# A change to a kernel

A Trainium2 kernel in raw Bass. Each change is traced through the code before it is run; then its result is given, and at the end why.

## The inputs

From the reference program:

~~~python
D_MODEL = 1024
BATCH = 1
SEQ = 256
DEPTH = 2
GRID_W = 64
CTX_LEN = 256
EPS = 1e-6
F32 = jnp.float32
MLA_HEADS = 4
MLA_Q_RANK = 256
MLA_KV_RANK = 128
MLA_NOPE = 64
MLA_ROPE = 32
MLA_V = 64
MLA_QK = MLA_NOPE + MLA_ROPE
Q_BLOCK = 128
ROPE_BASE = 10000.0
HG_HEADS = 4
HG_DK = 64
HG_DV = 64
ML_HEADS = 4
ML_DK = 64
ML_DV = 64
RT_HEADS = 4
RT_DK = 64
RT_DV = 64
CHUNK = 64
N_BRANCH = 4
BRANCH_W = 256
D_FF = 4 * D_MODEL
IN_SIZES = (
    MLA_Q_RANK, MLA_KV_RANK, MLA_ROPE,
    HG_HEADS * HG_DK, HG_HEADS * HG_DV, HG_HEADS * HG_DK, HG_HEADS * HG_DK, HG_HEADS * HG_DV,
    ML_HEADS * ML_DK, ML_HEADS * ML_DK, ML_HEADS * ML_DV, ML_HEADS * ML_DV, 4 * ML_HEADS,
    RT_HEADS * RT_DK, RT_HEADS * RT_DK, RT_HEADS * RT_DV, RT_HEADS * RT_DV,
    N_BRANCH * D_MODEL,
)
IN_WIDTH = sum(IN_SIZES)
kernel_name = 'hybrid_mla_hgrn2_mlstm_retention_dit'
~~~

The reference program's inputs, by name, type and shape:

~~~text
x: float32 [1, 256, 1024]
c: float32 [1, 1024]
ctx: float32 [1, 256, 1024]
c_ctx: float32 [1024]
w_mod: float32 [2, 1024, 6144]
b_mod: float32 [2, 6144]
norm1_g: float32 [2, 1024]
norm2_g: float32 [2, 1024]
w_in: float32 [2, 1024, 7856]
mla_qa_g: float32 [2, 256]
mla_kva_g: float32 [2, 128]
w_uq: float32 [2, 256, 384]
w_ukv: float32 [2, 128, 512]
mla_qn_g: float32 [2, 96]
mla_kn_g: float32 [2, 96]
hg_lb_raw: float32 [2, 256]
hg_norm_g: float32 [2, 64]
ml_gate_b: float32 [2, 16]
ml_norm_g: float32 [2, 64]
rt_decay_logit: float32 [2, 2, 4]
rt_norm_g: float32 [2, 64]
w_branch: float32 [2, 4, 256, 1024]
w_out: float32 [2, 1024, 1024]
w_ff1: float32 [2, 1024, 4096]
w_ff2: float32 [2, 4096, 1024]
~~~

## The kernel

This version passes the check below. Parts that the changes do not touch are left out, as marked.

~~~python
from contextlib import ExitStack
import concourse.bass as bass
from concourse import mybir
ALU = mybir.AluOpType
ACT = mybir.ActivationFunctionType
F32 = mybir.dt.float32
F32R = mybir.dt.float32r
BF16 = mybir.dt.bfloat16
U16 = mybir.dt.uint16
AX_X = mybir.AxisListType.X
P = 128
D = 1024
KD = D // P
# ... lines 14 to 26 left out
IN_COLS = {
    "ql": (0, 256), "kv": (256, 416),
    "hq": (416, 672), "hv": (672, 928), "hff": (928, 1184), "hfb": (1184, 1440), "hg": (1440, 1696),
# ... lines 30 to 43 left out
    def up(self, event):
        self.count += 1
        self.events[event] = self.count
        return self.sem, 1
    def at(self, event):
        return self.sem, self.reached.get(event, 1)
# ... lines 50 to 60 left out
def pack_of(key):
    _, l, b = key
# ... lines 63 to 67 left out
FIRST = 4
FIRST_TILES = [(name, j) for name in ("hff", "hfb") for j in range(2)]
# ... lines 70 to 73 left out
PARTED = [("in", n) for n in ("hff", "hfb", "hv", "hg", "mq", "mk", "mv", "mo", "rq", "rk", "rv", "rg")]
# ... lines 75 to 95 left out
def ff_product(l, f, j=1):
    kind, _, b, *half = ff_block(l, f)
# ... lines 98 to 100 left out
def weight_plan():
    plan = []
    for l in range(DEPTH):
        for n in ("hff", "hfb", "hq", "hv", "hg", "mq", "mk", "mv", "mo", "mg", "rq", "rk", "rv", "rg"):
# ... lines 105 to 124 left out
for _n, _w in (("ident", 128), ("ones", 128), ("upto", 128), ("from", 128), ("rotm", 128),
               ("rotr", 128), ("eps", 1), ("sel", 32), ("sel16", 16)):
# ... lines 127 to 130 left out
TB["pair"] = (1920, 1920 + 7 * 128)
NTB = 2816
NTR = 4 * 512 + 512
def build(nc, io, reached):
    with ExitStack() as ctx:
        def sb(name, cols, dt=F32):
            return ctx.enter_context(nc.sbuf_tensor(name, [P, cols], dt))
        signals = {}
        def signal(name):
            signals[name] = Signal(ctx.enter_context(nc.semaphore(name)), reached.get(name, {}))
            return signals[name]
        whi = [sb(f"whi{i}", KD * 256, F32R)[:, :] for i in range(2)]
        tf = sb("tf", NTF)
        tb = sb("tb", NTB, BF16)
        pair_mask = tb[:, TB["pair"][0]:TB["pair"][1]].bitcast(U16)
        par = sb("par", 2 * NPAR)
        SQ = sb("SQ", 2 * T)[:, :].rearrange("p (a t) -> p a t", a=2)
        RS = sb("RS", 2 * T)[:, :].rearrange("p (a t) -> p a t", a=2)
# ... lines 149 to 154 stand in the diff
        lden = sb("lden", 16)
        cs = sb("cs", KD * 2)
        wide = sb("wide", KD * 46)[:, :].rearrange("p (k c) -> p k c", k=KD)
        mrow = sb("mrow", 256)[:, :]
        modt = sb("modt", 2 * 96)
        coef = sb("coef", 2 * 32)
        lbt = sb("lbt", 16)
        small = sb("small", 256)
        sm = sb("sm", 64)
        with ExitStack() as shared:
            H, OUT, ACC, arena, X, ring = [shared.enter_context(nc.sbuf_tensor(name, [P, units * T], F32))
                                  for name, units in (("H", KD), ("OUT", 4), ("ACC", KD), ("arena", 45), ("X", KD),
                                                      ("ring", SLOTS * SLOT // T))]
        parts = ctx.enter_context(nc.sbuf_tensor("parts", [P, (3 * KD + 4 + 45 + SLOTS * SLOT // T) * T], F32R))
        X = X[:, :].rearrange("p (k t) -> p k t", k=KD)
        H = H[:, :].rearrange("p (k t) -> p k t", k=KD)
        ACC = ACC[:, :].rearrange("p (k t) -> p k t", k=KD)
        OUT = OUT[:, :].rearrange("p (n j t) -> p n j t", n=2, j=2)
# ... lines 173 to 175 left out
        def tab(name, rows=P):
            a, b = TF[name]
            return tf[0:rows, a:b]
# ... lines 179 to 185 left out
        modv = modt[:, :].rearrange("p (l m s) -> p l m s", l=2, m=48)
# ... lines 187 to 204 left out
        M_HI, M_LO = [part(i, KD).rearrange("p (k t) -> p k t", k=KD) for i in (0, 65)]
# ... lines 206 to 253 left out
        QL_SQ = [SQ[:, 1, :], RS[:, 0, :]]
# ... lines 255 to 267 left out
        s_first = [signal(f"first_modulation_loaded{i}") for i in range(2 * FIRST)]
# ... lines 269 to 273 left out
        s_sq = signal("squares")
        s_sum = signal("squares_summed")
        s_nrm = signal("normed")
# ... lines 277 to 339 left out
        for n, key in enumerate(plan):
            slot_count[n % SLOTS] += 16 * len(sources(key))
            ready.append(slot_count[n % SLOTS])
        def weights(pe, key, cols=None):
# ... lines 344 to 348 left out
        def read(eng, name):
            eng.wait_ge(*product.at(name))
            return bank_of(name)
        def freed(name, sig, event):
            new_frees[name] = (sig, event)
# ... lines 354 to 359 left out
        def _(pe):
            turn = [0]
            holder = {}
            def bank(name, fixed=None):
                b = ROTATING + fixed if fixed is not None else turn[0] % ROTATING
                turn[0] += fixed is None
                before = holder.get(b)
                if before is not None and frees:
                    sig, event = frees[before]
                    pe.wait_ge(*signals[sig].at(event))
                holder[b] = name
                new_banks[name] = b
                return PS[b]
            def dense(name, w, cols, rhs, kt, n, m=P):
                ps = bank(name)
# ... lines 375 to 378 left out
            def split(l, part):
                kind, c = part[0], 256
                if kind == "in":
                    a, b = IN_COLS[part[1]]
                    c = b - a
                return [w[:, 0:KD * c].rearrange("p (k c) -> p k c", k=KD) for w in (high_of(part), low_of(l, part))]
            def parted(key, l, part, j, x_hi, x_lo, n, first=None, m=P):
                w_hi, w_lo = split(l, part)
                ps = bank(key)
                c = slice(j * P, j * P + m)
                for k in range(KD):
# ... lines 390 to 393 left out
                    pe.matmul(ps[0:m, 0:n], w_hi[:, k, c], x_hi[:, k, 0:n], start=(k == 0), stop=False)
                    pe.matmul(ps[0:m, 0:n], w_hi[:, k, c], x_lo[:, k, 0:n], start=False, stop=False)
                    last = pe.matmul(ps[0:m, 0:n], w_lo[:, k, c], x_hi[:, k, 0:n], start=False, stop=(k == KD - 1))
                last.then_inc(*product.up(key))
            def value_step(l, name, j, k, ps):
                w_hi, w_lo = split(l, ("in", name))
                t = slice(j * P, (j + 1) * P)
                if j == 0 and k % 4 == 0:
                    pe.wait_ge(*s_ml.at(("w", l, ("in", name), k // 4)))
                pe.matmul(ps[:, 0:256], M_HI[:, k, t], w_hi[:, k, :], start=(k == 0), stop=False)
                pe.matmul(ps[:, 0:256], M_HI[:, k, t], w_lo[:, k, :], start=False, stop=False)
                last = pe.matmul(ps[:, 0:256], M_LO[:, k, t], w_hi[:, k, :], start=False, stop=(k == KD - 1))
                if k == KD - 1:
                    last.then_inc(*product.up((name, l, j)))
            def proj(l, name, j):
# ... lines 409 to 411 left out
                if name in VALUES:
                    ps = bank(key)
                    for k in range(KD):
                        value_step(l, name, j, k, ps)
                else:
                    parted(key, l, ("in", name), j, M_HI, M_LO,
                           nt if name in ("hq", "hg", "mq", "mo", "rq", "rg", "ql") else T,
                           m=32 if (name, j) == ("kv", 1) else P)
            def gate_products(l):
                new_last[("in", l, "mg")] = ("mgp", l)
                pe.wait_ge(*s_ml.at(("mg", l)))
                ps = bank(("mgp", l))
                for k in range(KD):
                    for x in (M_HI, M_LO):
                        last = pe.matmul(ps[0:32, :], MG_W[:, k, :], x[:, k, :], start=(k == 0 and x is M_HI),
                                         stop=(k == KD - 1 and x is M_LO))
                last.then_inc(*product.up(("mgp", l)))
            def gate_columns(l):
                pe.wait_ge(*s_pa.at(("mgc", l)))
                ps = bank(("mg", l, 0))
                for i in range(4):
                    last = pe.matmul(ps[:, i * 16:(i + 1) * 16], SG[0:32, 0, i * P:(i + 1) * P], tab("sel16", 32),
# ... lines 434 to 441 left out
            def modulation(key):
# ... lines 443 to 445 left out
                ps = bank(("mrow", pack), fixed=1) if i == 0 else PS[ROTATING + 1]
                modulate_rows(ps, w, i, i == 0, key == pack_end(pack)).then_inc(*product.up(key))
                new_last[key] = key
            def modulation_columns(pack):
                n = pack[2]
                pe.wait_ge(*s_row.at(("row", pack)))
                ps = bank(("mcol", pack))
                for j in range(2):
                    last = pe.matmul(ps[:, j * 2 * n:(j + 1) * 2 * n], mrow[:, j * P:(j + 1) * P], tab("sel")[:, 0:2 * n],
                                     start=True, stop=True)
                last.then_inc(*product.up(("mcol", pack)))
            def first_rows(i):
                if i == 0:
                    pe.wait_ge(*s_sil.at("wide"))
                ps = bank(("mrow", i), fixed=-2 + i % 2)
                for x in range(2):
                    pe.wait_ge(s_first[2 * i + x].sem, 16)
                    last = modulate_rows(ps, first_block(2 * i + x), x, x == 0, x == 1)
                last.then_inc(*product.up(("mrow", i)))
            def first_columns(i):
                pe.wait_ge(*s_row.at(("row", i)))
                ps = bank(("mcol", i), fixed=1)
                for j in range(2):
                    a = 256 * (i % 2) + j * P
                    last = pe.matmul(ps[:, 4 * j:4 * j + 4], SQ[:, 0, a:a + P], tab("sel")[:, 0:4], start=True, stop=True)
                last.then_inc(*product.up(("mcol", i)))
            def first_products(l):
                tiles = [(bank((name, l, j)), name, slice(j * P, (j + 1) * P)) for name, j in FIRST_TILES]
                if l == 0:
                    first_columns(0)
                    first_rows(1)
                for k in range(KD):
                    pe.wait_ge(*s_h.at(("h", l, 0, k)))
                    for ps, name, c in tiles:
                        w_hi, w_lo = split(l, ("in", name))
                        if k % 4 == 0:
                            pe.wait_ge(*s_ml.at(("w", l, ("in", name), k // 4)))
                        pe.matmul(ps[:, :], w_hi[:, k, c], M_HI[:, k, :], start=(k == 0), stop=False)
                        pe.matmul(ps[:, :], w_lo[:, k, c], M_HI[:, k, :], start=False, stop=False)
                    pe.wait_ge(*s_hl.at(("ml", l, k)))
                    for (ps, name, c), (_, j) in zip(tiles, FIRST_TILES):
                        last = pe.matmul(ps[:, :], split(l, ("in", name))[0][:, k, c], M_LO[:, k, :],
                                         start=False, stop=(k == KD - 1))
                        if k == KD - 1:
                            last.then_inc(*product.up((name, l, j)))
                            new_last[("in", l, name)] = (name, l, j)
                    if l == 0 and k % 2 == 0 and k // 2 + 1 < FIRST:
                        first_columns(k // 2 + 1)
                    if l == 0 and k % 2 == 1 and k // 2 + 2 < FIRST:
                        first_rows(k // 2 + 2)
# ... lines 496 to 509 stand in the diff
                    last = pe.matmul(ps[0:m, s * P:(s + 1) * P], columns[:, s:s + 1].broadcast_to([P, m]),
                                     tab("ident"), start=True, stop=True)
                last.then_inc(*product.up(key))
            def merge(l, n, ms=range(KD)):
                nt = T if l == 0 else LAT
                last_round = 1 if l == 0 else 0
                for m in ms:
                    j, i = divmod(m, 2)
                    slot = weights(pe, ("gate", l, n, j))
                    wb = slot[:, 2048:2560].rearrange("p (k c) -> p k c", k=2)
                    parted(("gt", l, n, m), l, ("gate", n, j), i, M_HI, M_LO, nt)
# ... lines 521 to 528 left out
            def branch_turn(n, l, g):
                pe.wait_ge(*s_ov.at(("on", n, l, g)))
                ps = bank(("ot", n, l, g))
                for j in range(2):
                    for i in range(2):
                        last = pe.transpose(ps[:, (2 * j + i) * P:(2 * j + i + 1) * P],
                                            RS[:, g, (2 * i + j) * P:(2 * i + j + 1) * P], tab("ident"))
                last.then_inc(*product.up(("ot", n, l, g)))
            def hgrn_level(l, L):
# ... lines 538 to 545 left out
                for c in range(nch):
                    if L and c % 2 == 0:
                        pe.wait_ge(*s_hm.at(("mask", l, L, c // 2)))
                    ps = bank(("hl", l, L, c))
                    w = 64 if 0 < L <= 32 else P
                    for h in range(HEADS):
                        for x in range(0, P, w):
                            t = slice(c * P + x, c * P + x + w)
# ... lines 554 to 556 left out
            def hgrn_cross(l):
                nseg = 2 if l == 0 else 1
                pe.wait_ge(*s_hd.at(("dec", l, 128)))
                for j in range(2):
                    for d in range(2):
                        ps = bank(("h128", l, j, d))
                        r = slice(64 * d, 64 * d + 64)
# ... lines 564 to 573 left out
                for h in range(HEADS):
                    ps = bank(("h256", l, h))
# ... lines 576 to 579 left out
            def hgrn_values(l):
# ... lines 581 to 584 left out
                for g in range(rounds):
                    ps = bank(("o", HG, l, g), fixed=g)
                    for i in range(2):
                        for h in range(HEADS):
                            for step in range(done, done + steps):
                                j, k = divmod(step, KD)
                                if k == 0:
                                    pv = bank(("rv", l, j))
# ... lines 593 to 610 left out
            def mlstm_rows(l):
                pe.wait_ge(*s_lv.at(("before", l, 1, 3)))
                ps = bank(("lF", l))
                out = ps[:, 0:32].rearrange("p (s d h) -> p s d h", s=4, d=2)
                pe.matmul(ps[:, 0:32], tab("ones"), lbefore.rearrange("p s d h -> p (s d h)"), start=True, stop=False)
                pe.matmul(out[:, :, 0, :], tab("upto"), logf[:, :, 0, :], start=False, stop=False)
                last = pe.matmul(out[:, :, 1, :], tab("from"), logf[:, :, 1, :], start=False, stop=True)
                last.then_inc(*product.up(("lF", l)))
            def mlstm_turn(l):
                for r, src in enumerate((GP, FP)):
                    pe.wait_ge(*s_lv.at(("cols", l, r)))
                    ps = bank(("lT", l, r))
                    for s in range(4):
                        last = pe.transpose(ps[0:64, s * P:(s + 1) * P], src[:, s, :], tab("ident"))
                    last.then_inc(*product.up(("lT", l, r)))
            def scores3(key, l, k, q, h):
                r = 64 * (h % 2)
                for b in range(3 if l == 0 else 2):
                    ps = bank((key, l, h, b))
# ... lines 630 to 635 left out
            def mlstm(l):
                nt = T if l == 0 else LAT
                pe.wait_ge(*s_lv.at(("rows", l)))
                ps = bank(("lm", l))
                for s in range(nt // P):
                    last = pe.transpose(ps[:, s * 64:(s + 1) * 64], RS[0:64, 1, s * P:(s + 1) * P],
                                        tab("ident", 64)[:, 0:64])
                last.then_inc(*product.up(("lm", l)))
                for h in range(HEADS):
                    for d in range(2):
                        ps = bank(("lM", l, h, d))
                        one = tab("ident")[32 * d:32 * d + 4, 32 * d + h:32 * d + h + 1].broadcast_to([4, P])
                        pe.matmul(ps[:, 0:nt], one, RS[32 * d:32 * d + 4, 0, 0:nt],
# ... lines 649 to 654 left out
            def mlstm_values(l, h):
                for d in range(2):
                    ps = bank(("lo", l, h, d))
# ... lines 658 to 669 left out
            def retention_turn(l):
                pe.wait_ge(*s_pv.at(("rk", l, 1)))
                for x, src in enumerate((RQ, RK)):
                    ps = bank(("rr", l, x))
                    pe.matmul(ps[:, :].rearrange("p (j t) -> p j t", j=2), tab("rotr"), src[:, :, 0:LAT],
                              start=True, stop=True).then_inc(*product.up(("rr", l, x)))
            def retention(l):
                merge(l, ML, ML_FILL[0])
                pe.wait_ge(*s_rv.at(("rot", l, 1)))
                outs = [bank(("o", RT, l, g), fixed=g) for g in range(2 if l == 0 else 1)]
# ... lines 680 to 695 left out
            def mla_heads(l):
# ... lines 697 to 699 left out
                ps = bank(("kvs", l))
                for s in range(4):
                    last = pe.matmul(ps[:, s:s + 1], SQ[:, 0, s * P:(s + 1) * P], tab("ones")[:, 0:1],
# ... lines 703 to 705 left out
                ps = bank(("qls", l))
                for s in range(nq):
                    for j in range(2):
                        last = pe.matmul(ps[:, s:s + 1], QL_SQ[j][:, s * P:(s + 1) * P], tab("ones")[:, 0:1],
# ... lines 710 to 713 left out
                spread(("kvb", l), aroot[:, 0:4], 4)
                spread(("qlb", l), aroot[:, 4:8], nq)
# ... lines 716 to 720 left out
                for h in range(HEADS):
                    ps = bank(("ak", l, h))
                    pe.matmul(ps[0:64, :], w[:, h, 0, :], AKV, start=True, stop=True)\
                        .then_inc(*product.up(("ak", l, h)))
                for s in range(4):
                    ps = bank(("av", l, s))
# ... lines 727 to 745 left out
            def mla_scores(l, h, g):
                if h + g == 0:
                    pe.wait_ge(*s_av.at(("rope", l, 1, 1)))
                for i in range(2):
                    q0 = g * LAT + i * P
                    k0 = 0 if g == 0 else LAT
                    ps = bank(("as", l, h, g, i))
                    pe.matmul(ps[:, 0:T - k0], AQ[0:QK, h, q0:q0 + P], AK[0:QK, h, k0:T], start=True, stop=True)\
                        .then_inc(*product.up(("as", l, h, g, i)))
            def mla_values(l, h, g, n):
                s0 = 0 if g == 0 else 2
                for i in range(2):
                    pe.wait_ge(*s_aa.at(("exp", l, h, g, i)))
                    ps = bank(("at", l, h, g, i))
                    for s in range(s0, 4):
                        last = pe.transpose(ps[:, s * P:(s + 1) * P], AP_[2 * (n % 2) + i][:, (s - s0) * P:(s - s0 + 1) * P],
                                            tab("ident"))
                    last.then_inc(*product.up(("at", l, h, g, i)))
            def mla_output(l, h, g, n):
                s0 = 0 if g == 0 else 2
                pe.wait_ge(*s_aa.at(("pt", l, h, g, 1)))
                ps = bank(("o", MLA, l, g), fixed=g) if h == 0 else PS[ROTATING + g]
# ... lines 768 to 770 left out
            def ff_multiply(l, f):
                nt = T if l == 0 else LAT
                kind, _, b, *half = ff_block(l, f)
                kt, width = (KD, 256) if kind == "ff1" else (16, P)
                w_hi, w_lo = [w.rearrange("p (k c) -> p k c", k=kt) for w in ff_parts(l, f)]
                x_hi, x_lo = (H_HI, H_LO) if kind == "ff1" else (HID_HI, HID_LO)
                for j in range(width // P):
                    key = ff_product(l, f, j)
                    ps = bank(key)
                    c = slice(j * P, (j + 1) * P)
                    for k in range(kt):
# ... lines 782 to 785 left out
                        pe.matmul(ps[:, 0:nt], w_hi[:, k, c], x_hi[:, k, 0:nt], start=(k == 0), stop=False)
                        pe.matmul(ps[:, 0:nt], w_hi[:, k, c], x_lo[:, k, 0:nt], start=False, stop=False)
                        last = pe.matmul(ps[:, 0:nt], w_lo[:, k, c], x_hi[:, k, 0:nt], start=False, stop=(k == kt - 1))
                    last.then_inc(*product.up(key))
            def ff_first(l):
                nt = T if l == 0 else LAT
                tiles = [(f, j, bank(ff_product(l, f, j))) for f in range(2) for j in range(2)]
                for k in range(KD):
                    pe.wait_ge(*s_h.at(("h", l, 1, k)))
                    for f, j, ps in tiles:
                        w_hi, w_lo = [w.rearrange("p (k c) -> p k c", k=KD)[:, k, j * P:(j + 1) * P] for w in ff_parts(l, f)]
                        if j == 0 and k % 4 == 0:
                            pe.wait_ge(*s_wlo.at((l, f, k // 4)))
                        pe.matmul(ps[:, 0:nt], w_hi, H_HI[:, k, 0:nt], start=(k == 0), stop=False)
                        pe.matmul(ps[:, 0:nt], w_lo, H_HI[:, k, 0:nt], start=False, stop=False)
                    pe.wait_ge(*s_hl.at(("hl", l, k)))
                    for f, j, ps in tiles:
                        w_hi = ff_parts(l, f)[0].rearrange("p (k c) -> p k c", k=KD)[:, k, j * P:(j + 1) * P]
                        last = pe.matmul(ps[:, 0:nt], w_hi, H_LO[:, k, 0:nt], start=False, stop=(k == KD - 1))
# ... lines 805 to 807 left out
            for l in range(DEPTH):
                nt = T if l == 0 else LAT
                rounds = range(2 if l == 0 else 1)
                if l == 0:
                    first_rows(0)
                norm_sum(l, 0)
                first_products(l)
                def fill(tiles):
                    for name, j in tiles:
# ... lines 817 to 888 left out
        def _(sp):
# ... lines 890 to 904 left out
            def load_first(i):
                for x in range(2):
                    a = (i + FIRST * x) * 2048
# ... lines 908 to 916 left out
            for n in range(3, len(plan)):
# ... lines 918 to 923 left out
                if plan[n] == ("in", 1, "hq"):
                    for i, ks in enumerate((slice(0, 6), slice(6, KD))):
# ... lines 926 to 941 left out
        def _(act):
            def square(l, w, k):
# ... lines 944 to 948 left out
                act.activation(ACC[:, k, 0:n], X[:, k, 0:n], ACT.Square, scale=D ** -0.5)\
                    .then_inc(*s_sq.up(("sq", l, w, k)))
            def norm(l, w):
                n = T if (w == 0 or l == 0) else LAT
                if w == 0 and l:
                    part_high(l, ("in", "hff"))
                    part_high(l, ("in", "hfb"))
                for k in range(KD) if w or l == 0 else [KD - 1]:
                    if w == 1 and k in (0, 2, 4):
                        part_high(l, ("out", 1 + k // 2))
                    square(l, w, k)
                    if w == 1 and k in (4, 6):
                        split_high(l, k // 2 - 2)
                if l == 0 and w == 0:
                    first_rows(0)
                    part_high(l, ("in", "hff"))
# ... lines 965 to 972 stand in the diff
                high, raw = (H_HI, NR) if w else (M_HI, ACC)
                for k in range(KD):
                    act.wait_ge(*s_nrm.at(("n", l, w, k)))
                    for s in range(n // LAT):
                        a = slice(s * LAT, (s + 1) * LAT)
                        last = act.activation(high[:, k, a], raw[:, k, a], ACT.Identity, bias=shift[:, k, s:s + 1])
                    last.then_inc(*s_h.up(("h", l, w, k)))
                    if l == 0 and w == 0 and k % 2 == 1 and k // 2 + 2 < FIRST:
                        first_rows(k // 2 + 2)
            def first_rows(i):
                ps = read(act, ("mrow", i))
                freed(("mrow", i), "modulation_rows", ("row", i))
                if i >= 2:
                    act.wait_ge(*product.at(("mcol", i - 2)))
                act.activation(SQ[:, 0, 256 * (i % 2):256 * (i % 2) + 256], ps[:, 0:256], ACT.Copy)\
                    .then_inc(*s_row.up(("row", i)))
            def modulation_rows(pack):
                act.wait_ge(*product.at(pack_end(pack)))
                if PACKS.index(pack):
                    act.wait_ge(*product.at(("mcol", PACKS[PACKS.index(pack) - 1])))
                freed(("mrow", pack), "modulation_rows", ("row", pack))
# ... lines 994 to 1012 left out
            def merged_high(l, ks):
                nt = T if l == 0 else LAT
                for k in ks:
                    act.wait_ge(*s_ma.at(("acc", l, MLA, k)))
                    act.activation(A_HI[:, k, 0:nt], ACC[:, k, 0:nt], ACT.Copy).then_inc(*s_mh.up(("a", l, k)))
            def split_high(l, f):
# ... lines 1019 to 1023 left out
                for x in range(2):
                    a = slice(1024 * x, 1024 * (x + 1))
                    act.activation(ff_parts(l, f)[0][:, a], raw[:, a], ACT.Copy).then_inc(*s_whi.up((l, f, x)))
            def hidden(l, m):
# ... lines 1028 to 1030 left out
                if m >= 2:
                    act.wait_ge(*s_fp.at(("sq", l, m - 2)))
                r = RS[:, m % 2, 0:nt]
# ... lines 1034 to 1038 left out
            def evac(l, name, j):
                nt = T if l == 0 else LAT
                key = (name, l, j)
                if name in ("hff", "hfb"):
                    ps = read(act, key)
                    r = 0 if name == "hff" else 64
# ... lines 1045 to 1080 left out
            def branch(n, l):
# ... lines 1082 to 1092 left out
                for g in rounds:
                    act.wait_ge(*s_ov.at(("sum", n, l, g)))
                    act.activation(broot[:, g, :], bsum[:, g, :], ACT.Sqrt, bias=tab("eps"), scale=1.0 / HD)\
# ... lines 1096 to 1110 left out
            def log_sigmoid_parts(a, b, src):
# ... lines 1112 to 1115 left out
                last = act.activation(b, a, ACT.Ln, bias=1.0)
# ... lines 1117 to 1155 left out
            def mla_latents(l):
# ... lines 1157 to 1178 left out
                act.activation(aroot[:, 0:4], ps[:, 0:4], ACT.Sqrt, bias=tab("eps"), scale=1.0 / 128)\
# ... lines 1180 to 1182 left out
                act.activation(aroot[:, 4:4 + nt // P], ps[:, 0:nt // P], ACT.Sqrt, bias=tab("eps"), scale=1.0 / 256)\
                    .then_inc(*s_aa.up(("qlrt", l)))
            def mla_head_norms(l):
# ... lines 1186 to 1198 left out
                for x in range(2):
                    n = nt if x == 0 else T
                    for h in range(HEADS):
# ... lines 1202 to 1207 left out
                        act.activation(AP_[h][0:QK, 0:n], ps[0:QK, 0:n], ACT.Ln, bias=tab("eps", QK))\
# ... lines 1209 to 1214 left out
            def mla_exp(l, h, g, n):
                w = T if g == 0 else LAT
                for i in range(2):
# ... lines 1218 to 1223 left out
                    act.activation(AP_[c][:, 0:w], ps[:, 0:w], ACT.Exp, bias=sm[:, 52 + c:53 + c], scale=QK ** -0.5,
# ... lines 1225 to 1242 left out
            for l in range(DEPTH):
# ... lines 1244 to 1248 left out
                for name in ("hff", "hfb", "hq"):
# ... lines 1250 to 1310 left out
                    if m > 0 and l + 1 < DEPTH:
                        square(l + 1, 0, m - 1)
                    if 0 < f and f + 2 < FF_STEPS:
                        split_high(l, f + 2)
                    if first:
                        hidden(l, 2 * ff_block(l, f)[2] + 1)
                    if f in FF_PACKS and l == 0:
                        modulation_rows(FF_PACKS[f])
        @block.vector
# ... lines 1320 to 1327 stand in the diff
                    first_modulation(0)
# ... lines 1329 to 1336 stand in the diff
                        first_modulation(k // 2)
# ... lines 1338 to 1344 stand in the diff
                input_low(l, w, KD - 1)
            def input_low(l, w, k):
                n = T if (w == 0 or l == 0) else LAT
                raw, high, low = (NR, H_HI, H_LO) if w else (ACC, M_HI, M_LO)
                dve.wait_ge(*s_h.at(("h", l, w, k)))
                if l and not w:
                    dve.wait_ge(s_spill[k // 6].sem, 16)
                for s in range(n // LAT):
                    a = slice(s * LAT, (s + 1) * LAT)
                    last = dve.scalar_tensor_tensor(out=low[:, k, a], in0=raw[:, k, a],
                                                    scalar=modv[:, l, 24 * w + k, s:s + 1], in1=high[:, k, a],
                                                    op0=ALU.add, op1=ALU.subtract)
                last.then_inc(*s_hl.up((("ml", "hl")[w], l, k)))
            def sum_square(l, w, k):
                n = T if (w == 0 or l == 0) else LAT
                dve.wait_ge(*s_sq.at(("sq", l, w, k)))
                if k > 1:
                    dve.wait_ge(*s_sum.at(("sum", l, w, k - 1)))
                dve.tensor_tensor(ACC[:, 0, 0:n], ACC[:, 0, 0:n], ACC[:, k, 0:n], ALU.add)\
                    .then_inc(*s_sum.up(("sum", l, w, k)))
            def part_low(l, part):
                i = place[part_key(l, part)]
                raw = ring[:, (i % SLOTS) * SLOT:(i % SLOTS + 1) * SLOT]
                hi, lo = high_of(part), low_of(l, part)
                a, b = IN_COLS[part[1]] if part[0] == "in" else (0, 256)
                h = KD * (b - a) // 2
                for x in range(2):
                    c = slice(h * x, h * (x + 1))
                    dve.wait_ge(*s_mh.at(("w", l, part, x)))
                    dve.tensor_tensor(lo[:, c], raw[:, c], hi[:, c], ALU.subtract).then_inc(*s_ml.up(("w", l, part, x)))
# ... lines 1375 to 1380 left out
            def merged_low(l, ks):
                nt = T if l == 0 else LAT
                for k in ks:
                    dve.wait_ge(*s_mh.at(("a", l, k)))
                    dve.tensor_tensor(A_LO[:, k, 0:nt], ACC[:, k, 0:nt], A_HI[:, k, 0:nt], ALU.subtract)\
                        .then_inc(*s_ml.up(("a", l, k)))
            def split_low(l, f):
# ... lines 1388 to 1390 left out
                for x in range(2):
                    a = slice(1024 * x, 1024 * (x + 1))
# ... lines 1393 to 1395 left out
            def hidden(l, m):
                nt = T if l == 0 else LAT
                dve.wait_ge(*s_f1.at(("high", l, m)))
                dve.wait_ge(*s_fp.at(("sq", l, m)))
                dve.tensor_tensor(HID_LO[:, m % 16, 0:nt], SG[:, m % 3, 0:nt], HID_HI[:, m % 16, 0:nt], ALU.subtract)\
                    .then_inc(*s_f2.up(("hid", l, m)))
            def first_modulation(i):
                ps = read(dve, ("mcol", i))
                freed(("mcol", i), "modulation", ("first", i))
                m = modv[:, 0, 0:16, :].rearrange("p (x q j) s -> p q j x s", x=2, q=FIRST)[:, i]
                b = prm(0, "bmod")[:, 0:16].rearrange("p (x q j) -> p q j x", x=2, q=FIRST)[:, i]
# ... lines 1407 to 1409 left out
                k = slice(2 * i, 2 * i + 2)
                dve.scalar_tensor_tensor(out=coefv[:, 0, 0, k], in0=modv[:, 0, 8 + 2 * i:10 + 2 * i, :], scalar=1.0,
                                         in1=prm(0, "g1")[:, k].unsqueeze(2).broadcast_to([P, 2, 2]),
                                         op0=ALU.add, op1=ALU.mult).then_inc(*s_mod.up(("coef", 0, 0, i)))
                dve.wait_ge(*s_mod.at(("coef", 0, 0, i)))
            def modulation(pack):
# ... lines 1416 to 1418 left out
                m = slice(2 * b, 2 * b + 2 * n)
                dve.tensor_tensor(modv[:, l, m, :].rearrange("p (x j) s -> p j x s", j=2),
# ... lines 1421 to 1423 left out
                for w, scale in ((0, 4), (1, 16)):
                    if (l or w) and b <= scale < b + n:
# ... lines 1426 to 1428 left out
                        dve.scalar_tensor_tensor(out=coefv[:, l, w], in0=modv[:, l, 24 * w + 8:24 * w + 16, :], scalar=1.0,
                                                 in1=prm(l, ("g1", "g2")[w]).unsqueeze(2).broadcast_to([P, KD, 2]),
                                                 op0=ALU.add, op1=ALU.mult).then_inc(*s_mod.up(("coef", l, w)))
                        dve.wait_ge(*s_mod.at(("coef", l, w)))
            def evac(l, name, j):
# ... lines 1434 to 1448 left out
                elif name == "mk":
                    ps = read(dve, key)
                    last = dve.tensor_scalar(LK[:, j, :], ps[:, :], HD ** -0.5, None, ALU.mult)
# ... lines 1452 to 1459 left out
            def hgrn_gates(l):
                for name in ("hff", "hfb"):
# ... lines 1462 to 1465 left out
                for h in range(HEADS):
                    dve.tensor_scalar(KT[:, h, :], KT[:, h, :], oml[:, h:h + 1], None, ALU.mult)
                    last = dve.tensor_scalar(FT[:, h, :], FT[:, h, :], oml[:, h:h + 1], lb[:, h:h + 1], ALU.mult, ALU.add)
                last.then_inc(*s_hd.up(("kf", l)))
            def hgrn_place(l, L):
                if l == 0 and L == 1:
                    dve.wait_ge(s_masks.sem, 16)
                for c in range(4 if l == 0 else 2):
# ... lines 1474 to 1476 left out
                    if L == 0:
                        last = dve.tensor_tensor(PT[:, :, c, :], src, tab("ident").unsqueeze(1).broadcast_to([P, 4, P]),
                                                 ALU.mult)
# ... lines 1480 to 1486 left out
            def hgrn_decay0(l):
# ... lines 1488 to 1490 left out
                dve.tensor_tensor(QT[:, :, 0:nt], QT[:, :, 0:nt], FT[:, :, 0:nt], ALU.mult)\
                    .then_inc(*s_hd.up(("decq", l, 1)))
            def hgrn_decay(l, L):
# ... lines 1494 to 1504 left out
                def scale(a, rows, t0, t1, side):
# ... lines 1506 to 1509 left out
                    return dve.tensor_tensor(v, v, f, ALU.mult)
                fw, bw = slice(0, 64), slice(64, 128)
# ... lines 1512 to 1521 left out
                dve.tensor_tensor(F_AT[2 * L], f[:, :, :, 0], f[:, :, :, 1], ALU.mult).then_inc(*s_hd.up(("gate", l, 2 * L)))
# ... lines 1523 to 1528 left out
            def branch(n, l):
                gain = prm(l, {HG: "hgn", ML: "mln", RT: "rtn"}[n]) if n != MLA else None
                rounds = range(2 if l == 0 else 1)
                for g in rounds:
# ... lines 1533 to 1535 left out
                    dve.tensor_reduce(bsum[:, g, :], SQ[:, g, :].rearrange("p (x f) -> p x f", f=HD), AX_X, ALU.add)\
                        .then_inc(*s_ov.up(("sum", n, l, g)))
                for g in rounds:
# ... lines 1539 to 1549 left out
                    dve.reciprocal(r, r).then_inc(*s_ov.up(("orc", n, l, g)))
# ... lines 1551 to 1553 left out
                    dve.tensor_tensor(RS[:, g, :].rearrange("p (x f) -> p x f", f=HD),
                                      src.rearrange("p (x f) -> p x f", f=HD),
                                      r.unsqueeze(2).broadcast_to([P, 8, HD]), ALU.mult)\
                        .then_inc(*s_ov.up(("on", n, l, g)))
                if n in (HG, ML):
                    part_low(l, ("gate", n, 0))
# ... lines 1560 to 1615 left out
            def mlstm_rows(l):
# ... lines 1617 to 1622 left out
                dve.memset(RS[rows, 0, :], 0.0).then_inc(*s_lv.up(("mz", l)))
# ... lines 1624 to 1634 left out
                dve.tensor_tensor(RS[rows, 1, :], ps[rows, :], RS[rows, 0, :], ALU.add).then_inc(*s_lv.up(("rows", l)))
# ... lines 1636 to 1661 left out
            def mlstm_out(l, h):
                n = 4 if l == 0 else 2
                for d in range(2):
# ... lines 1665 to 1675 left out
                    dve.reciprocal(t, t).then_inc(*s_lv.up(("rcp", l, h, d)))
# ... lines 1677 to 1691 left out
            def retention_turn(l):
                for x, src in enumerate((RQ, RK)):
# ... lines 1694 to 1698 left out
                    dve.tensor_tensor(tmp, ps[:, :].rearrange("p (j t) -> p j t", j=2),
                                      RSIN.unsqueeze(1).broadcast_to([P, 2, LAT]), ALU.mult).then_inc(*s_rv.up(("sin", l, x)))
# ... lines 1701 to 1721 left out
            def mla_latents(l):
# ... lines 1723 to 1728 left out
                dve.reciprocal(aroot[:, 0:4 + nt // P], aroot[:, 0:4 + nt // P]).then_inc(*s_av.up(("rec", l)))
# ... lines 1730 to 1732 left out
                dve.scalar_tensor_tensor(out=AKV, in0=AKV, scalar=prm(l, "kva"), in1=ps[:, :],
                                         op0=ALU.mult, op1=ALU.mult).then_inc(*s_av.up(("kvn", l)))
# ... lines 1735 to 1752 left out
            def mla_head_norms(l):
                nt = T if l == 0 else LAT
                merge(l, ML, [2, 3])
                for x in range(2):
                    src = (AQ, AK)[x]
                    n = nt if x == 0 else T
                    for h in range(HEADS):
                        dve.wait_ge(*s_aa.at(("hrt", l, x, h)))
                        dve.scalar_tensor_tensor(out=src[0:QK, h, 0:n], in0=src[0:QK, h, 0:n],
                                                 scalar=prm(l, ("qn", "kn")[x], QK), in1=AP_[h][0:QK, 0:n],
                                                 op0=ALU.mult, op1=ALU.mult).then_inc(*s_av.up(("hn", l, x, h)))
# ... lines 1764 to 1788 left out
            def residual(l, product_key, event):
                nt = T if l == 0 else LAT
                _, _, w, m = event
# ... lines 1792 to 1813 left out
            dve.tensor_scalar(lbt[:, 12:16], lbt[:, 4:8], -1.0, 1.0, ALU.mult, ALU.add).then_inc(*s_mod.up("oml"))
# ... lines 1815 to 1907 left out
        def _(pool):
            def masks(l, L):
# ... lines 1910 to 1913 left out
                for g in range(nch // 2):
# ... lines 1915 to 1917 left out
                    pool.tensor_tensor(*v, m, ALU.mult).then_inc(*s_hm.up(("mask", l, L, g)))
# ... lines 1919 to 1927 left out
            def hidden(l, m):
# ... lines 1929 to 1933 left out
                pool.tensor_tensor(SG[:, m % 3, 0:nt], r, r, ALU.mult).then_inc(*s_fp.up(("sq", l, m)))
# ... lines 1935 to 2105 left out
~~~

## The check

Each version is built for the chip and then run in the instruction-level simulator with its race detector on. The run must end, and the outputs must be finite and agree with the reference within bounds. A version can fail by a data race, a semaphore race, a deadlock, NaN or inf, wrong values, a read of memory that it has not written, or a refusal by the build. The simulator fills memory that was never written with NaN and refuses most reads of bytes that still belong to an earlier tile.

## Change 1, to the kernel above

~~~diff
--- before.py
+++ after.py
@@ -149,6 +149,7 @@
         SG = sb("SG", 3 * T)[:, :].rearrange("p (a t) -> p a t", a=3)
         zero4 = sb("zero4", 4)[:, :]
         aroot = sb("aroot", 8 + 32)
+        norm_root = aroot[:, 8:12]
         bsum = sb("bsum", 16)[:, :].rearrange("p (g x) -> p g x", g=2)
         broot = sb("broot", 16)[:, :].rearrange("p (g x) -> p g x", g=2)
         asum = sb("asum", 16)[:, :].rearrange("p (g x) -> p g x", g=2)
@@ -496,14 +497,12 @@
             def norm_sum(l, w):
                 n = T if (w == 0 or l == 0) else LAT
                 ps = bank(("ss", l, w), fixed=0)
-                if l == 0 and w == 0:
-                    for k in range(KD):
-                        pe.wait_ge(*s_sq.at(("sq", l, w, k)))
-                        last = pe.matmul(ps[:, 0:n], tab("ones"), ACC[:, k, 0:n], start=(k == 0), stop=(k == KD - 1))
-                else:
-                    pe.wait_ge(*s_sum.at(("sum", l, w, KD - 1)))
-                    last = pe.matmul(ps[:, 0:n], tab("ones"), ACC[:, 0, 0:n], start=True, stop=True)
+                pe.wait_ge(*s_sum.at(("sum", l, w, KD - 1)))
+                for i in range(n // P):
+                    last = pe.matmul(ps[:, i:i + 1], ACC[:, 0, i * P:(i + 1) * P], tab("ones")[:, 0:1], start=True, stop=True)
                 last.then_inc(*product.up(("ss", l, w)))
+                pe.wait_ge(*s_sum.at(("recip", l, w)))
+                spread(("rs", l, w), norm_root, n // P)
             def spread(key, columns, nt, m=P):
                 ps = bank(key)
                 for s in range(nt):
@@ -965,8 +964,7 @@
                     part_high(l, ("in", "hfb"))
                 ps = read(act, ("ss", l, w))
                 freed(("ss", l, w), "squares", ("rt", l, w))
-                r = RS[:, 0, 0:n]
-                act.activation(r, ps[:, 0:n], ACT.Sqrt, bias=tab("eps")).then_inc(*s_sq.up(("rt", l, w)))
+                act.activation(norm_root[:, 0:n // P], ps[:, 0:n // P], ACT.Sqrt, bias=tab("eps")).then_inc(*s_sq.up(("rt", l, w)))
                 shift = modv[:, l, 24 * w:24 * w + KD, :]
                 if l == 0 and w == 0:
                     first_rows(1)
@@ -1320,8 +1318,8 @@
         def _(dve):
             def norm(l, w):
                 n = T if (w == 0 or l == 0) else LAT
-                if l or w:
-                    sum_square(l, w, KD - 1)
+                for k in [KD - 1] if l or w else range(1, KD):
+                    sum_square(l, w, k)
                 if l == 0 and w == 0:
                     for i in range(2):
                         dve.wait_ge(s_input[i].sem, 16)
@@ -1329,8 +1327,9 @@
                     part_low(l, ("in", "hff"))
                     part_low(l, ("in", "hfb"))
                 dve.wait_ge(*s_sq.at(("rt", l, w)))
-                dve.reciprocal(RS[:, 0, 0:n], RS[:, 0, 0:n]).then_inc(*s_sum.up(("recip", l, w)))
-                dve.wait_ge(*s_sum.at(("recip", l, w)))
+                dve.reciprocal(norm_root[:, 0:n // P], norm_root[:, 0:n // P]).then_inc(*s_sum.up(("recip", l, w)))
+                rs = read(dve, ("rs", l, w))
+                freed(("rs", l, w), "normed", ("n", l, w, KD - 1))
                 raw = NR if w else ACC
                 for k in range(KD):
                     if l == 0 and w == 0 and k and k % 2 == 0:
@@ -1338,7 +1337,7 @@
                     for s in range(n // LAT):
                         a = slice(s * LAT, (s + 1) * LAT)
                         last = dve.scalar_tensor_tensor(out=raw[:, k, a], in0=X[:, k, a], scalar=coefv[:, l, w, k, s:s + 1],
-                                                        in1=RS[:, 0, a], op0=ALU.mult, op1=ALU.mult)
+                                                        in1=rs[:, a], op0=ALU.mult, op1=ALU.mult)
                     last.then_inc(*s_nrm.up(("n", l, w, k)))
                     if k:
                         input_low(l, w, k - 1)
~~~

### Trace

1. The diff, in order.
 - Buffers: `norm_root = aroot[:, 8:12]`, four fp32 columns inside the existing 40-column `aroot`. No growth.
 - PE `norm_sum`: the first norm loses its eight accumulating matmuls. All norms now wait for `("sum", l, w, KD - 1)` and put one column per 128 tokens in the bank of `("ss", l, w)` (fixed 0). PE then waits for `("recip", l, w)` and calls `spread`, which takes a rotating bank under `("rs", l, w)`.
 - ACT `norm`: Sqrt writes `norm_root` instead of `RS[:, 0]`.
 - DVE `norm`, start: for l=0, w=0, `sum_square` now runs for k = 1..7.
 - DVE `norm`, middle: the reciprocal acts on `norm_root`. DVE then reads PSUM `rs`, and `freed` ties that bank to `("n", l, w, KD - 1)` of "normed".
 - DVE `norm`, loop: `in1` is `rs[:, a]` instead of `RS[:, 0, a]`.

2. Is the new sum right? `sum_square` waits for `("sq", 0, 0, k)`. At k=1 that value also covers k=0, since both come from ACT's strict FIFO and increments attach to the activations. At k=2, and so on to k=7, the guard `if k > 1` waits for the preceding `("sum", ...)`, so the in-place adds into `ACC[:, 0]` are ordered. PE waits for `("sum", 0, 0, 7)`. With lhsT = `ACC[:, 0, i*128:(i+1)*128]` and rhs = one column of ones, `ps[t, i]` is the sum over 128 partitions for token t. For n=512 that makes four columns, matching `norm_root`'s width of 4. Each matmul has start=True. The Trainium skill's PSUM page says such a matmul clears bits over the bank and leaves data alone, so columns 0..2 survive the write of column 3. Values are right.

3. Is `spread` right? Its printed matmul multiplies `columns[:, s:s + 1].broadcast_to([P, m])` transposed by the identity, giving `ps[m, t] = norm_root[t, s]`, the reciprocal root of token s*128+t on every partition. That is the broadcast the DVE multiply needs. With n=512 the result fills 2048 bytes, one bank.

4. Are the new operands legal and ordered? DVE's `scalar_tensor_tensor` has X in SBUF, `rs` in PSUM and a pointer scalar in SBUF: one PSUM tensor input, which is allowed. `norm_root` is written by ACT, then by DVE after `("rt", l, w)`, then read by PE after `("recip", l, w)`. DVE's removed wait for its own reciprocal is replaced by `read(dve, ("rs", l, w))`, which follows PE's read of it. Whether another user of `aroot[:, 8:40]` overlaps cannot be told; the lines are left out. The printed users are `aroot[:, 0:4]` and `aroot[:, 4:8]`.

5. PE now waits for a DVE event inside `norm_sum`. What must DVE do first at l=0, w=0? PE's program order in the main loop is:
 - `first_rows(0)`, incrementing `product` for `("mrow", 0)`;
 - `norm_sum(0, 0)`: the ss matmuls, increment for `("ss", 0, 0)`, then `pe.wait_ge(*s_sum.at(("recip", 0, 0)))`, then the spread;
 - `first_products(0)`: four `bank` calls, then `first_columns(0)`, whose last matmul increments `product` for `("mcol", 0)`.
 
 DVE's program order in `norm(0, 0)` is:
 - `sum_square` for k = 1..7;
 - under `if l == 0 and w == 0:`, the two waits for `s_input`, then `first_modulation(0)`;
 - the `part_low` calls, the wait for `("rt", 0, 0)`, and only then `dve.reciprocal(norm_root...)` with its increment for `("recip", 0, 0)`.

 `first_modulation(0)` begins with `ps = read(dve, ("mcol", 0))`, and `read` is `eng.wait_ge(*product.at(name))`.

6. Can either wait be met? By the printed PE calls, `product` has counted mrow 0 as 1 and ss as 2; the rs spread would be 3 and mcol 0 would be 4. DVE needs 4. PE halts with `product` at 2, because the recip increment is behind DVE's wait. PE's only increments for mcol 0 are in `first_columns(0)`, behind PE's own wait. `s_sum` at that moment holds 7, from the sums k = 1..7, and recip is the eighth event, so PE's wait cannot pass on an older count either. Each queue is in order at its sequencer, so neither engine can step over its wait. This is a closed cycle, PE on DVE and DVE on PE. In the old code PE did not wait for recip in `norm_sum`; it went straight on to `first_columns(0)`, so DVE got through.

7. Does ACT open the cycle? After the Sqrt, ACT runs `first_rows(1)`, which reads `("mrow", 1)`; PE issues that product after `first_columns(0)`, so ACT stops too. Nothing in ACT increments `s_sum` or `product`.

8. Do the banks fit, were that cycle absent? PSUM has 8 banks, and `PS[ROTATING + 1]` must exist, so ROTATING is at most 6. With 6, `first_rows(i)` takes `ROTATING - 2 + i % 2`, banks 4 and 5. The printed calls before `first_products(0)` take no other rotating bank. Before the change its four tiles sat in 0, 1, 2, 3. Now rs takes 0 and the tiles take 1, 2, 3, 4, with `("hfb", 0, 1)` in bank 4.
 - Taking bank 4 waits for the free of mrow 0, `("row", 0)`, which ACT issues before it waits for ss; that closes.
 - At k=1, `first_rows(2)` asks for bank 4, whose holder is `("hfb", 0, 1)`. `frees` for it names its evacuation, which follows the product increment made only at k = KD - 1 = 7.
 - PE would wait at k=1 for an event that needs its own k=7. This is a second deadlock, independent of the first.

9. The later norms. For w=1 or l=1, DVE's path to recip has no `first_modulation`, so the printed lines show no such cycle. The `rs` bank is freed by `("n", l, w, 7)`; DVE reaches it by waiting for `s_h` of preceding k through `input_low`, and ACT supplies that from `s_nrm`. This closes.

10. Weighing. The arithmetic, operand rules and buffer order hold where printed. The first fault met is the PE/DVE cycle at the very first norm: PE waits for `("recip", 0, 0)` before `first_columns(0)`, and DVE waits for `("mcol", 0)` before the reciprocal. It holds on every schedule. The bank 4 wait at k=1 stands behind it with the same class of failure. No race or bad value precedes them in the printed code. The forecast is a deadlock.

Verdict before the run: it deadlocks (chance of passing: 2 in 100).

### Result

The version deadlocked.

~~~text
DeadlockException: Deadlock detected!
simulate(): machine quiescent with 32 timeline(s) still parked — deadlock:
  core 0 I-10298: parked on SemWait { wait: SyncWait { sync_type: semaphore, id: 100, ant_name: Some("product"), wait_mode: sem_ge_imm, wait_value: Some(5), wait_reg: None }, receive_overhead_ns: 8 }
  core 0 I-12099: parked on SemWait { wait: SyncWait { sync_type: semaphore, id: 100, ant_name: Some("product"), wait_mode: sem_ge_imm, wait_value: Some(4), wait_reg: None }, receive_overhead_ns: 7 }
  core 0 I-14704: parked on SemWait { wait: SyncWait { sync_type: semaphore, id: 127, ant_name: Some("hgrn_decayed"), wait_mode: sem_ge_imm, wait_value: Some(2), wait_reg: None }, receive_overhead_ns: 35 }
[cut]
~~~

## Trying a fix

Steps 5 to 8 found both faults. The second message line, "product" at 4, is DVE's wait for mcol 0; the first, at 5, is ACT's for mrow 1. The repair tried here produces mcol 0 before PE waits for recip, and keeps rs out of the rotation, whose shift step 8 shows blocking bank 4.

~~~diff
--- before.py
+++ after.py
@@ -474,5 +474,4 @@
                 tiles = [(bank((name, l, j)), name, slice(j * P, (j + 1) * P)) for name, j in FIRST_TILES]
                 if l == 0:
-                    first_columns(0)
                     first_rows(1)
                 for k in range(KD):
@@ -502,8 +501,10 @@
                     last = pe.matmul(ps[:, i:i + 1], ACC[:, 0, i * P:(i + 1) * P], tab("ones")[:, 0:1], start=True, stop=True)
                 last.then_inc(*product.up(("ss", l, w)))
+                if l == 0 and w == 0:
+                    first_columns(0)
                 pe.wait_ge(*s_sum.at(("recip", l, w)))
-                spread(("rs", l, w), norm_root, n // P)
-            def spread(key, columns, nt, m=P):
-                ps = bank(key)
+                spread(("rs", l, w), norm_root, n // P, fixed=0)
+            def spread(key, columns, nt, m=P, fixed=None):
+                ps = bank(key, fixed=fixed)
                 for s in range(nt):
                     last = pe.matmul(ps[0:m, s * P:(s + 1) * P], columns[:, s:s + 1].broadcast_to([P, m]),
~~~

PE now supplies mcol 0 before it waits for recip, so DVE can reach the reciprocal. The rs product follows ss in fixed bank 0, after ACT has read ss, and the four first tiles keep their old banks. The remaining risks are left-out uses of aroot columns 8 to 11, and left-out PE work after a later norm_sum that DVE may need before recip. Neither looks likely, so a pass is expected. Chance of passing: 80 in 100.

The patched version passed the check.

The run confirms the two hunks together: `norm_sum` ends, and the outputs agree. It was not run on a chip. No run tested the moved `first_columns(0)` without `fixed=0`, so the bank 4 fault, which the try counts as found, is not proven, nor is the need for `fixed=0`; both rest on the left-out value of ROTATING.

The patch cures the cycle and keeps the whole change. It gives up the early release of fixed bank 0, now held until `("n", l, w, KD - 1)`.

## Why change 1 failed

The deciding rule comes from the code: each wait stands ahead of the increment that the other engine needs, and an engine cannot step over its wait. Before the change PE did not wait for the reciprocal in `norm_sum`, so it reached `first_columns(0)` although DVE had the same order. A chip would hang too (not run): the Trainium skill's page on debugging hangs names unsatisfiable semaphore waits as a cause.

The trace in hindsight. The forecast was right. Step 5 decided it, by setting PE's wait for recip against DVE's `read(dve, ("mcol", i))`; step 6 closed the cycle, and its count for DVE and step 7's stopped ACT match the two printed waits on `product`.

Step 8's second deadlock was not reached by this run. It rests on the left-out value of ROTATING and on an evacuation entry in `frees`. The patched version avoids it by giving rs the fixed bank. Step 4's doubt about other users of `aroot[:, 8:40]` rests on left-out lines; the patched version still uses `norm_root`, and no clash shows in the simulator.

To carry over. When an engine gains a wait on another engine's result, list what that other engine waits for before it produces the result, and check that none of it depends, directly or through a third engine, on work that the first engine issues after the new wait. When an added product takes a rotating bank, renumber the later ones against banks used at fixed positions.
